# A change to a kernel

A Trainium2 kernel in Tile. Each change is traced through the code before it is run; then its result is given, and at the end why.

## The inputs

From the reference program:

~~~python
D_MODEL = 1024
BATCH = 1
SEQ = 512
DEPTH = 2
N_HEADS_A = 4
HEAD_DIM_A = 128
WIDTH_A = N_HEADS_A * HEAD_DIM_A
CONV_A = 4
CHUNK = 64
SSM_WIDTH = 512
SSM_GROUP = 16
N_GROUPS = SSM_WIDTH // SSM_GROUP
SSM_STATE = 64
D_IN_AB = 4 * WIDTH_A + 2 * N_HEADS_A + SSM_WIDTH
D_MIX_AB = WIDTH_A + SSM_WIDTH
POOL_WINDOWS = (2, 4, 8, 16)
POOL_GROUP = D_MODEL // len(POOL_WINDOWS)
MEM_LEN = 256
N_HEADS_X = 4
HEAD_DIM_X = D_MODEL // N_HEADS_X
D_FF = 2816
CONV_FFN = 3
RMS_EPS = 1e-6
N_EVEN = (DEPTH + 1) // 2
N_ODD = DEPTH // 2
kernel_name = "hybrid_deltanet_s5_pool_decoder"
~~~

The reference program's inputs, by name, type and shape:

~~~text
x: float32 [1, 512, 1024]
mem: float32 [1, 256, 1024]
norm_mix_g: float32 [2, 1024]
norm_xa_g: float32 [2, 1024]
norm_ffn_g: float32 [2, 1024]
norm_mem_g: float32 [1024]
norm_final_g: float32 [1024]
w_in_ab: float32 [1, 1024, 2568]
conv_qkv_a: float32 [1, 4, 1536]
a_log_a: float32 [1, 4]
dt_bias_a: float32 [1, 4]
onorm_g_a: float32 [1, 128]
ssm_lambda_re: float32 [1, 32, 64]
ssm_lambda_im: float32 [1, 32, 64]
ssm_b_re: float32 [1, 32, 64, 16]
ssm_b_im: float32 [1, 32, 64, 16]
ssm_c_re: float32 [1, 32, 16, 64]
ssm_c_im: float32 [1, 32, 16, 64]
ssm_d: float32 [1, 32, 16]
ssm_log_dt: float32 [1, 32]
w_glu_b: float32 [1, 512, 512]
b_glu_b: float32 [1, 512]
w_out_ab: float32 [1, 1024, 1024]
pool_w: float32 [1, 4, 256, 256]
pool_scale: float32 [1, 1024]
xa_wq: float32 [2, 1024, 1024]
xa_wkv: float32 [2, 1024, 2048]
xa_wo: float32 [2, 1024, 1024]
ffn_w_up: float32 [2, 1024, 5632]
ffn_conv: float32 [2, 3, 5632]
ffn_w_down: float32 [2, 2816, 1024]
~~~

## The kernel

This version passes the check below. Parts that the changes do not touch are left out, as marked.

~~~python
import math
from contextlib import ExitStack
import numpy as np
import concourse.bass as bass
import concourse.bacc as bacc
import concourse.tile as tile
from concourse import mybir
from concourse.bass_utils import run_bass_kernel_spmd
from concourse.masks import make_identity
F32 = mybir.dt.float32
F32R = mybir.dt.float32r
I32 = mybir.dt.int32
# ... lines 13 to 18 left out
MEM = 256
# ... lines 20 to 23 left out
EPS = 1e-6
# ... lines 25 to 32 left out
    SMALL[_n] = (_c, _w)
    _c += _w
NSMALL = _c
class Net:
    def __init__(self, tc, A, ctx):
        self.tc, self.nc, self.A = tc, tc.nc, A
        nc = self.nc
# ... lines 40 to 46 stand in the diff
        self.rp = P("rp", 2)
# ... lines 48 to 53 stand in the diff
        nc.scalar.dma_start(self.small, A["small"])
        self.ident = self.cp.tile([128, 128], F32, name="ident")
        make_identity(nc, self.ident)
        self.ones = self.cp.tile([128, 128], F32, name="ones")
        nc.gpsimd.memset(self.ones, 1.0)
    def sm(self, name, i=0, n=1):
        o, w = SMALL[name]
        return self.small[:, o + i : o + i + n]
    def nm(self, s):
        self.n += 1
        return f"{s}_{self.n}"
# ... lines 65 to 71 stand in the diff
    def _prep(self, i):
        nc = self.nc
        src = self.units[i]
        n = src.shape[1]
        raw = self.wp.tile([128, n], F32, tag="raw", bufs=3, name=self.nm("raw"))
        nc.sync.dma_start(raw, src)
        H = self.wp.tile([128, n], F32R, tag="wh", bufs=4, name=self.nm("wh"))
        L = self.wp.tile([128, n], F32R, tag="wl", bufs=4, name=self.nm("wl"))
        nc.scalar.copy(H, raw)
        nc.vector.tensor_tensor(L, raw, H.bitcast(F32), ALU.subtract)
# ... lines 82 to 92 left out
        mm(ps, wh, xh, start=start, stop=False)
        mm(ps, wh, xl, start=False, stop=False)
        mm(ps, wl, xh, start=False, stop=stop)
    def split_from(self, src, s="hl", shape=(128, T)):
        H = self.t(F32R, s + "h", shape)
        L = self.t(F32R, s + "l", shape)
        self.nc.scalar.copy(H, src)
        self.nc.vector.tensor_tensor(L, src, H.bitcast(F32), ALU.subtract)
        return H, L
    def rsqrt(self, v, n, s="rs"):
        nc = self.nc
        y = self.tiny(n, s)
        t = self.tiny(n, s + "t")
        hv = self.tiny(n, s + "v")
        nc.vector.tensor_scalar(y.bitcast(I32), v.bitcast(I32), 1, None, ALU.logical_shift_right)
        nc.vector.tensor_scalar(y.bitcast(I32), y.bitcast(I32), -1.0, float(0x5F3759DF), ALU.mult, ALU.add)
        nc.vector.tensor_scalar_mul(hv, v, -0.5)
        for _ in range(3):
            nc.vector.tensor_mul(t, y, y)
            nc.vector.tensor_mul(t, t, hv)
            nc.vector.scalar_tensor_tensor(y, t, 1.5, y, ALU.add, ALU.mult)
        return y
    def norm_begin(self, gname, gi, n=T):
        return dict(g=gname, gi=gi, n=n, hl=[], acc=None, cnt=0, last=None)
    def norm_tile(self, N, x, split=True, hl=None):
# ... lines 118 to 121 left out
        if split:
            g = self.sm(N["g"], N["gi"] * KT + k)
            H, L = hl or (self.t(F32R, "xh", (128, n)), self.t(F32R, "xl", (128, n)))
            nc.scalar.activation(H, x, AF.Copy, scale=g)
            nc.vector.scalar_tensor_tensor(L, x, g, H.bitcast(F32), ALU.mult, ALU.subtract)
            N["hl"].append((H, L))
# ... lines 128 to 137 left out
    def norm_end(self, N, eps=EPS, div=D):
        nc = self.nc
        nt = N["n"] // 128
        ps = self.psum("ss")
        for c in range(nt):
            nc.tensor.matmul(ps[:, c : c + 1], N["acc"][:, c * 128 : (c + 1) * 128], self.ones[:, 0:1], start=True, stop=True)
        v = self.tiny(nt, "ms")
        nc.vector.tensor_scalar(v, ps[:, :nt], 1.0 / div, eps, ALU.mult, ALU.add)
        N["r"] = self.rsqrt(v, nt)
        return N["r"]
    def row(self, r, cols, s="rB", sb=True):
        nc = self.nc
        ps = self.psum("row")
        for j, c in enumerate(cols):
            nc.tensor.matmul(ps[:, j * 128 : (j + 1) * 128], r[:, c : c + 1].to_broadcast([128, 128]), self.ident, start=True, stop=True)
# ... lines 153 to 156 left out
        nc.scalar.copy(B, ps[:, :n])
        return B
    def sel_const(self):
        self.sel = self.cp.tile([128, 32], F32R, name="sel")
        self.nc.vector.memset(self.sel.bitcast(F32), 0.0)
        for i in range(3):
            p = slice(32 * i, 32 * i + 32)
            self.nc.scalar.copy(self.sel[p, :], self.ident[p, p])
    def rows3(self, r, n):
        nc = self.nc
        v = nc.vector
        R = self.rp.tile([128, 128], F32, tag="R3", name=self.nm("R3"))
        v.memset(R, 0.0)
        t = self.tiny(n, "r3")
        part = lambda i: R[:, 32 * i : 32 * i + n]
        v.tensor_copy(part(0).bitcast(F32R), r)
        v.tensor_tensor(t, r, part(0), ALU.subtract)
        v.tensor_copy(part(1).bitcast(F32R), t)
        v.tensor_tensor(part(2).bitcast(F32R), t, part(1), ALU.subtract)
        ps = self.psum("R3")
        nc.tensor.transpose(ps[:, :128], R, self.ident)
        RT = self.rp.tile([128, 128], F32R, tag="RT", name=self.nm("RT"))
        nc.scalar.copy(RT, ps[:, :128])
        return RT
    def rowr(self, RT, cols):
        ps = self.psum("row")
        for j, c in enumerate(cols):
            self.nc.tensor.matmul(ps[:, j * 128 : (j + 1) * 128], self.sel[:, c : c + 1].to_broadcast([128, 128]), RT, start=True, stop=True)
        return ps
    def kv(self, out):
        nc = self.nc
        N = self.norm_begin("g_mem", 0, MEM)
        for q in range(2):
            H4, L4 = (self.zp.tile([128, 4, MEM], F32R, tag="z", name=self.nm("mz")) for _ in range(2))
# ... lines 191 to 197 left out
        r = rB = None
        for m in range(KT):
            w = self.w()
            ps = self.psum("kp")
            for k in range(KT):
                sl = slice(k * 128, (k + 1) * 128)
                self.mm3(ps[:, :MEM], (w[0][:, sl], w[1][:, sl]), N["hl"][k], k == 0, k == KT - 1)
                if k == 3 or (k == 7 and m != 1):
                    yield
# ... lines 207 to 211 left out
            if m == 1:
                rB = self.row(r, (0, 1))
# ... lines 214 to 216 left out
            for mm, pp in todo:
                if mm % 2 == 0:
                    tmp, H2, L2 = (self.t(d, q, (128, 2, MEM)) for d, q in ((F32, "kt"), (F32R, "kh"), (F32R, "kl")))
                e = mm % 2
                nc.vector.tensor_tensor(tmp[:, e, :], pp[:, :MEM], rB, ALU.mult)
                nc.scalar.copy(H2[:, e, :], tmp[:, e, :])
                nc.vector.tensor_tensor(L2[:, e, :], tmp[:, e, :], H2[:, e, :].bitcast(F32), ALU.subtract)
                ks.append((H2[:, e, :], L2[:, e, :]))
            if m == 1:
                yield
        for nb in range(2):
            pss = [self.psum("vp") for _ in range(2)]
            for q in range(4):
                w = self.w()
                for kk in range(2):
# ... lines 232 to 237 left out
                    if k < 7:
                        yield
            for mt in range(2):
                H = self.t(F32R, "vh")
                L = self.t(F32R, "vl")
                nc.scalar.activation(H, pss[mt], AF.Copy, scale=r[:, mt : mt + 1])
                nc.vector.scalar_tensor_tensor(L, pss[mt], r[:, mt : mt + 1], H.bitcast(F32), ALU.mult, ALU.subtract)
                vs.append((H, L))
            yield
    def attention(self, x, N, kv, after):
# ... lines 248 to 259 left out
        def S(h):
# ... lines 261 to 281 left out
            for c in range(4):
                pp = ptok[h][c // 2][:, c % 2, :]
# ... lines 284 to 316 left out
    def proj_residual(self, x, hl, after, lead, stages):
# ... lines 318 to 338 left out
        for m in range(lead, KT):
            part(m, 0, n)
            yield
    def ffn(self, l, x, N, after):
        nc = self.nc
        rB = None
        hid = []
        def up(j, half):
            return self.proj_ps(N)
        def taps(j, half, ps):
            h = self.t(F32, "h")
            nc.vector.tensor_tensor(h, ps, rB, ALU.mult)
# ... lines 351 to 353 left out
            nc.scalar.activation(a, h, AF.Copy, scale=cw(2))
            nc.vector.scalar_tensor_tensor(a[:, 1:], h[:, : T - 1], cw(1), a[:, 1:], ALU.mult, ALU.add)
            nc.vector.scalar_tensor_tensor(a[:, 2:], h[:, : T - 2], cw(0), a[:, 2:], ALU.mult, ALU.add)
            if half == 0:
                nc.scalar.activation(a, a, AF.Silu)
            return a
        def join(g, v):
            nc.vector.tensor_tensor(g, g, v, ALU.mult)
            hid.append(self.split_from(g, "f"))
        for gi, (j0, j1) in enumerate(GROUPS):
            hid.clear()
            for j in range(j0, j1):
                p0 = up(j, 0)
                if rB is None:
                    r = self.norm_end(N)
                    p1 = up(j, 1)
                    rB = self.row(r, range(4))
# ... lines 371 to 379 left out
    def pool_mixer(self, x, N, bg):
        nc = self.nc
        ws = [self.w(), self.w()]
        def mm(m):
            gi, e = m // 2, m % 2
            w = ws[gi // 2]
            ps = self.psum("pl")
# ... lines 387 to 392 left out
        self.run(bg, 3)
        rB = self.row(r, range(4))
        order = (0, 1, 6, 7, 4, 5, 2, 3)
        for m in order:
# ... lines 397 to 401 left out
            nc.vector.tensor_tensor(z, pss[m], rB, ALU.mult)
            cur, sh = z, 1
            while sh < win:
# ... lines 405 to 407 left out
                nc.scalar.copy(s[:, :sh], cur[:, :sh])
# ... lines 409 to 411 left out
            nc.vector.scalar_tensor_tensor(d, cur, 1.0 / win, z, ALU.mult, ALU.subtract)
            nc.vector.scalar_tensor_tensor(x[m], d, self.sm("pool_scale", m), x[m], ALU.mult, ALU.add)
            self.run(bg, 2)
    def run(self, bg, n=None):
        while n is None or n > 0:
            if next(bg, bg) is bg:
                return
            if n is not None:
                n -= 1
# ... lines 421 to 427 left out
    def final(self, x, N, out):
        nc = self.nc
        rB = self.row(self.norm_end(N), range(4))
        for m in range(KT):
            o = self.t(F32, "fo")
            nc.vector.scalar_tensor_tensor(o, x[m], self.sm("g_final", m), rB, ALU.mult, ALU.mult)
            nc.sync.dma_start(out[m], o)
    def exp_tiny(self, x, n, em1=False):
        nc = self.nc
        v = nc.vector
        xc, k, r, p = (self.tiny(n, s) for s in ("ex", "ek", "er", "ep"))
        v.tensor_scalar(xc, x, -87.0, 87.0, ALU.max, ALU.min)
        v.tensor_scalar(k, xc, 1.4426950408889634, 12582912.0, ALU.mult, ALU.add)
        v.tensor_scalar(k, k, 12582912.0, None, ALU.subtract)
        v.scalar_tensor_tensor(r, k, -0.693359375, xc, ALU.mult, ALU.add)
        v.scalar_tensor_tensor(r, k, 2.12194440e-4, r, ALU.mult, ALU.add)
        v.tensor_scalar_mul(p, r, 1.0 / 5040)
        for c in (720.0, 120.0, 24.0, 6.0, 2.0, 1.0):
            v.scalar_tensor_tensor(p, p, 1.0 / c, r, ALU.add, ALU.mult)
        v.tensor_scalar(xc.bitcast(I32), k, 127.0, 8388608.0, ALU.add, ALU.mult)
        o = self.tiny(n, "eo")
        if em1:
            v.tensor_mul(o, p, xc)
            v.scalar_tensor_tensor(o, xc, -1.0, o, ALU.add, ALU.add)
        else:
            v.scalar_tensor_tensor(o, p, 1.0, xc, ALU.add, ALU.mult)
        return o
    def log1p_tiny(self, e, n):
        v = self.nc.vector
        s, z, p = (self.tiny(n, q) for q in ("ls", "lz", "lp"))
# ... lines 458 to 467 left out
    def dn_consts(self):
        nc = self.nc
        self.triu = self.cp.tile([128, 128], F32, name="triu")
        nc.gpsimd.memset(self.triu, 1.0)
        nc.gpsimd.affine_select(self.triu, self.triu, pattern=[[1, 128]], base=0, channel_multiplier=-1, compare_op=ALU.is_ge, fill=0.0)
# ... lines 473 to 477 left out
    def proj_ps(self, N):
        w = self.w()
        ps = self.psum("in")
        for k in range(KT):
            sl = slice(k * 128, (k + 1) * 128)
            self.mm3(ps, (w[0][:, sl], w[1][:, sl]), N["hl"][k], k == 0, k == KT - 1)
        return ps
    def scaled(self, ps, rB, s):
        h = self.t(F32, s)
        self.nc.vector.tensor_tensor(h, ps, rB, ALU.mult)
        return h
    def proj_in(self, N, rB, s):
        return self.scaled(self.proj_ps(N), rB, s), rB
    def conv_silu(self, h, ci):
        nc = self.nc
        a = self.t(F32, "cv")
        cw = lambda i: self.sm("conv", ci * 4 + i)
        nc.scalar.activation(a, h, AF.Copy, scale=cw(3))
        for sh in (1, 2, 3):
            nc.vector.scalar_tensor_tensor(a[:, sh:], h[:, : T - sh], cw(3 - sh), a[:, sh:], ALU.mult, ALU.add)
        nc.scalar.activation(a, a, AF.Silu)
        return a
    def sumsq(self, tiles, s):
        nc = self.nc
        ps = self.psum(s)
        for h, x in enumerate(tiles):
            sq = self.t(F32, "sq")
            nc.scalar.activation(sq, x, AF.Square)
            for c in range(4):
                nc.tensor.matmul(ps[:, h * 4 + c : h * 4 + c + 1], sq[:, c * 128 : (c + 1) * 128], self.ones[:, 0:1], start=True, stop=True)
        return ps
    def mixer0(self, N, kv_out):
        nc = self.nc
        v = nc.vector
        CS = [slice(c * 128, (c + 1) * 128) for c in range(4)]
        b3 = lambda t: t.rearrange("p (c s) -> p c s", c=4)
        wba = self.mp.tile([128, KT, 8], F32, name="wba")
        nc.scalar.dma_start(wba, self.A["wba"].rearrange("p (k c) -> p k c", c=8))
        wb = self.zp.tile([128, KT, 128], F32R, tag="z", name="wb")
# ... lines 517 to 522 stand in the diff
        rB = self.row(r, range(4))
        kT = [self.conv_silu(self.scaled(kps[h], rB, "k"), 4 + h) for h in range(2)]
        psb = self.psum("ba")
        for k in range(KT):
            for i in range(2):
# ... lines 528 to 535 stand in the diff
        bt = self.tiny(32, "bt").rearrange("p (c j) -> p c j", c=4)
        v.tensor_copy(bt, psb[:, :, 32:40])
        v.tensor_tensor(bt, bt, psb[:, :, 0:8], ALU.add)
        ba = self.mp.tile([128, 32], F32, name="ba")
        v.tensor_tensor(ba.rearrange("p (j c) -> p c j", c=4), bt, r.rearrange("p (c o) -> p c o", o=1).to_broadcast([128, 4, 8]), ALU.mult)
        z = self.tiny(16, "z")
        for h in range(4):
            v.tensor_scalar(z[:, h * 4 : h * 4 + 4], ba[:, 16 + h * 4 : 20 + h * 4], self.sm("dt_bias", h), None, ALU.add)
        ein = self.tiny(36, "ein")
        v.tensor_scalar_mul(ein[:, 0:16], ba[:, 0:16], -1.0)
        na = self.tiny(16, "na")
        v.tensor_scalar_mul(na, z, -1.0)
        v.tensor_tensor(ein[:, 16:32], z, na, ALU.min)
        v.tensor_copy(ein[:, 32:36], self.sm("a_log", 0, 4))
        eo = self.exp_tiny(ein, 36)
        beta = self.mp.tile([128, 16], F32, name="beta")
        v.tensor_scalar(beta, eo[:, 0:16], 1.0, None, ALU.add)
        v.reciprocal(beta, beta)
        lp = self.log1p_tiny(eo[:, 16:32], 16)
# ... lines 555 to 566 stand in the diff
        G3 = self.mp.tile([128, 48], F32, name="G3")
        v.tensor_copy(G3[:, 0:16], psg[:, 0:16])
# ... lines 569 to 591 stand in the diff
            d = self.t(F32, "dec")
            for c in range(4):
# ... lines 594 to 600 stand in the diff
            for c in range(4):
                nc.tensor.transpose(ps[:, CS[c]], vT[h][:, CS[c]], self.ident)
            x1 = self.t(F32, "bv")
            for c in range(4):
                hc = 4 * h + c
                nc.scalar.activation(x1[:, CS[c]], ps[:, CS[c]], AF.Copy, scale=beta[:, hc : hc + 1])
# ... lines 607 to 614 stand in the diff
        v.tensor_mul(sK, rk, beta)
        v.tensor_mul(sK, sK, eG)
        KhT, At, Kbg, Kbar = [], [], [], []
        Zin = self.zp.tile([128, 32, 32], F32, tag="z", name=self.nm("Zin"))
        nc.gpsimd.memset(Zin, 0.0)
        Kb = []
        def khat(h):
            ps = self.rowr(Rk, range(4 * h, 4 * h + 4))
            kh = self.t(F32, "kh")
            v.tensor_tensor(kh, kT[h], ps, ALU.mult)
            KhT.append(kh)
            ps = self.rowr(RG, range(16 + 4 * h, 20 + 4 * h))
            kb = self.t(F32, "kb")
            Kb.append(kb)
            v.tensor_tensor(kb, kh, ps, ALU.mult)
        def amat(h):
            ps = self.psum("At")
            for c in range(4):
                nc.tensor.matmul(ps[:, CS[c]], KhT[h][:, CS[c]], Kb[h][:, CS[c]], start=True, stop=True)
            a = self.t(F32, "At")
            v.tensor_tensor(a, ps, decT[h], ALU.mult)
            At.append(a)
            for b in range(4):
                o = Zin[32 * b : 32 * b + 32, :, 4 * h : 4 * h + 4]
                i = b3(a)[32 * b : 32 * b + 32, :, 32 * b : 32 * b + 32]
                nc.scalar.copy(o.rearrange("p t c -> p c t"), i)
        def ktok(h):
            ps = self.psum("kt")
            for c in range(4):
                nc.tensor.transpose(ps[:, CS[c]], kT[h][:, CS[c]], self.ident)
            x1 = self.t(F32, "kbg")
# ... lines 646 to 695 stand in the diff
                nc.tensor.matmul(ps[:, CS[c]], KhT[h][:, CS[c]], qT[h][:, CS[c]], start=True, stop=True)
            a = self.t(F32, "qk")
            v.tensor_tensor(a, ps, decT[h], ALU.mult)
            QK.append(a)
            ps = self.rowr(Rk, range(16 + 4 * h, 20 + 4 * h))
# ... lines 701 to 746 stand in the diff
                E = self.t(F32, "E")
                nc.gpsimd.tensor_tensor(b3(E), b3(At[h]), self.mk[:, lev : lev + 1, :].to_broadcast([128, 4, 128]), ALU.mult)
                ps = self.psum("Y")
                for c in range(4):
                    nc.tensor.matmul(ps[:, CS[c]], E[:, CS[c]], Xl[h][:, CS[c]], start=True, stop=True)
                Y = self.t(F32, "Y")
                nc.scalar.copy(Y, ps)
                Ys.append(Y)
            return Ys
        def Xstage(lev, Ys):
            for h in range(4):
                p2 = self.psum("Xu")
                for c in range(4):
                    nc.tensor.matmul(p2[:, CS[c]], Ys[h][:, CS[c]], Xu[h][:, CS[c]], start=True, stop=True)
                if lev == 0:
                    p1 = self.psum("Xl")
                    for c in range(4):
# ... lines 764 to 778 stand in the diff
            for c in range(4):
                nc.tensor.matmul(ps[:, CS[c]], Xu[h][:, CS[c]], bV[h][:, CS[c]], start=True, stop=True)
            a = self.t(F32, "U")
            nc.scalar.copy(a, ps)
            U.append(a)
            ps = self.psum("W")
            for c in range(4):
                nc.tensor.matmul(ps[:, CS[c]], Kbg[h][:, CS[c]], Xu[h][:, CS[c]], start=True, stop=True)
# ... lines 787 to 794 stand in the diff
            if c:
                self.run(bg, 1)
                pw = self.psum("wS")
                for h in range(4):
                    nc.tensor.matmul(pw[:, CS[h]], WT[h][:, CS[c]], S[:, CS[h]], start=True, stop=True)
                vn = self.t(F32, "vn")
                for h in range(4):
                    v.tensor_tensor(vn[:, CS[h]], U[h][:, CS[c]], pw[:, CS[h]], ALU.subtract)
                vns = [vn[:, CS[h]] for h in range(4)]
            else:
                vns = [U[h][:, CS[0]] for h in range(4)]
            self.run(bg, 1)
            if c < 3:
                pS = self.psum("S")
                for h in range(4):
                    nc.tensor.matmul(pS[:, CS[h]], Kbar[h][:, CS[c]], vns[h], start=True, stop=True)
# ... lines 811 to 813 left out
                else:
                    for h in range(4):
                        hc = 4 * h + c
                        v.scalar_tensor_tensor(Sn[:, CS[h]], S[:, CS[h]], eGL[:, hc : hc + 1], pS[:, CS[h]], ALU.mult, ALU.add)
            po = self.psum("o")
            for h in range(4):
                if c:
                    nc.tensor.matmul(po[:, CS[h]], S[:, CS[h]], qg[h][:, CS[c]], start=True, stop=False)
                nc.tensor.matmul(po[:, CS[h]], vns[h], QK[h][:, CS[c]], start=c == 0, stop=True)
# ... lines 823 to 831 stand in the diff
        m2 = self.tiny(16, "m2")
        v.tensor_mul(m2, c_, c_)
        v.tensor_tensor(m2, m2, pso[:, :16], ALU.mult)
# ... lines 835 to 841 stand in the diff
            ps = self.rowr(Ro, range(4 * h, 4 * h + 4))
            a = self.t(F32, "ya")
            v.scalar_tensor_tensor(a, oT[h], self.sm("onorm"), gs[h], ALU.mult, ALU.mult)
# ... lines 845 to 859 stand in the diff
        y = lambda s, n=16: self.tiny(n, s)
        j4 = lambda t: t.rearrange("p (j k) -> p j k", k=4)
        one = lambda t, k: j4(t)[:, :, k : k + 1].rearrange("p j o -> p (j o)")
        kv = self.cp.tile([128, 4], F32, name="kvec")
        for k in range(4):
            nc.gpsimd.memset(kv[:, k : k + 1], float(k + 1))
        kb = kv.rearrange("p (o k) -> p o k", o=1).to_broadcast([128, 16, 4])
        jb = lambda t: t.rearrange("p (j o) -> p j o", o=1).to_broadcast([128, 16, 4])
        dt = self.exp_tiny(self.sm("log_dt", 0, 16), 16)
# ... lines 869 to 872 left out
        em1 = self.exp_tiny(X4, 64, em1=True)
# ... lines 874 to 876 left out
        v.tensor_scalar(k, k, 12582912.0, None, ALU.subtract)
# ... lines 878 to 896 left out
        self.lp = lp = self.mp.tile([128, 3, 16, 5], F32, name="lp")
# ... lines 898 to 902 left out
        self.m4 = self.mp.tile([128, 16], F32, name="m4")
        v.tensor_scalar(self.m4, one(em1, 3), 1.0, None, ALU.add)
        rot = self.mp.tile([128, 2, 16], F32, name="rot")
# ... lines 906 to 932 left out
        self.bs = self.mp.tile([128, 2, 16, 4], F32, name="bs")
# ... lines 934 to 937 left out
        r16 = self.mp.tile([128, 2, 16], F32, name="r16s")
        q15 = lambda i: self.rQ[:, i, :, 15:16].rearrange("p j o -> p (j o)")
        g = nc.gpsimd
        ta, tb = (self.mp.tile([128, 16], F32, name=q) for q in ("r16a", "r16b"))
        g.tensor_tensor(ta, q15(0), rot[:, 0, :], ALU.mult)
        g.tensor_tensor(tb, q15(1), rot[:, 1, :], ALU.mult)
        g.tensor_tensor(r16[:, 0, :], ta, tb, ALU.subtract)
        g.tensor_tensor(ta, q15(0), rot[:, 1, :], ALU.mult)
# ... lines 946 to 951 stand in the diff
        tmp = self.mp.tile([128, 2, 16, n // 2], F32, name=s + "t")
        g.memset(T_[:, 0, :, 0:1], 1.0)
        g.memset(T_[:, 1, :, 0:1], 0.0)
        g.tensor_copy(T_[:, :, :, 1:2], r.rearrange("p q (j o) -> p q j o", o=1))
        m = 2
        while m < n:
            for o, cnt, base, mul in ((m, 1, m // 2, m // 2), (m + 1, m - 1, 1, m)):
                sh = [128, 16, cnt]
                A_, B_ = (T_[:, q, :, mul : mul + 1].to_broadcast(sh) for q in range(2))
                c_, s_ = (T_[:, q, :, base : base + cnt] for q in range(2))
                co, so = (T_[:, q, :, o : o + cnt] for q in range(2))
                t0, t1 = (tmp[:, q, :, :cnt] for q in range(2))
# ... lines 964 to 967 left out
                g.tensor_tensor(co, co, t0, ALU.subtract)
# ... lines 969 to 971 left out
    def ssm_weights(self, ut):
# ... lines 973 to 978 left out
        Bc = lambda q: bcz[:, q, :].rearrange("p (j o c) -> p j o c", j=4, o=1).to_broadcast(S4)
        Sc = lambda t: t.rearrange("p j (l o) -> p j l o", o=1).to_broadcast(S4)
        v4 = lambda t: t.rearrange("p (j l c) -> p j l c", j=4, l=4)
        def combo(out, a, sa, b, sb, sub):
            t = self.t(F32, "sw")
            g.tensor_tensor(out, a, sa, ALU.mult)
            g.tensor_tensor(v4(t), b, sb, ALU.mult)
            g.tensor_tensor(out, out, v4(t), ALU.subtract if sub else ALU.add)
        br, bi = Sc(self.bs[:, 0, js, :]), Sc(self.bs[:, 1, js, :])
# ... lines 988 to 995 stand in the diff
        g.tensor_tensor(v4(t), Bc(3), l_r, ALU.mult)
        g.tensor_tensor(cim[:, :, 1:5, :], Bc(2), l_n, ALU.mult)
        g.tensor_tensor(cim[:, :, 1:5, :], cim[:, :, 1:5, :], v4(t), ALU.subtract)
        z3 = lambda q: bcz[:, q, :].rearrange("p (j o c) -> p j o c", j=4, o=1)
        nc.scalar.copy(cre[:, :, 0:1, :], z3(2))
        nc.scalar.activation(cim[:, :, 0:1, :], z3(3), AF.Copy, scale=-1.0)
# ... lines 1002 to 1004 left out
        Pa = lambda q: self.rP[:, q, js, :].rearrange("p j (a o) -> p j a o", o=1).to_broadcast(S8)
        Qb = lambda q: self.rQ[:, q, js, :].rearrange("p j (o b) -> p j o b", o=1).to_broadcast(S8)
# ... lines 1007 to 1009 left out
        g.tensor_tensor(ct, ct, tt, ALU.subtract)
# ... lines 1011 to 1016 left out
        for src in (wr, wi):
            o = self.t(F32, "rep")
            nc.scalar.copy(v4(o), v4(src)[:, :, 3:4, :].to_broadcast(S4))
            rep.append(o)
        return dict(wr=wr, wi=wi, rep=rep, cre=cre, cim=cim, ct=ct, st=st)
    def ssm_stationary(self, W):
        nc = self.nc
        g = nc.gpsimd
        wr, wi, rep, cre, cim = (W[k] for k in ("wr", "wi", "rep", "cre", "cim"))
        w1 = []
        for src in (wr, wi):
            ps = self.psum("w1")
            for j in range(4):
                nc.tensor.transpose(ps[:, j * 128 : j * 128 + 128], src[:, j * 128 : j * 128 + 128], self.ident)
            o = self.t(F32, "w1")
            nc.scalar.copy(o, ps)
            w1.append(o)
        ps = self.psum("w3")
        for j in range(4):
            for q, (b, c) in enumerate(((rep[0], cre), (rep[1], cim))):
                nc.tensor.matmul(ps[:, j * 128 : j * 128 + 128], b[:, j * 128 : j * 128 + 128], c[:, j, 0:4, :], start=q == 0, stop=q == 1)
        w3 = self.t(F32, "w3", (128, 4, 128))
        g.memset(w3, 0.0)
        p3 = ps.rearrange("p (j c) -> p j c", j=4)
        for tau in range(4):
            r = slice(tau * 32, tau * 32 + 32)
            nc.scalar.copy(w3[r, :, tau * 32 :], p3[r, :, : 128 - tau * 32])
        W.update(w1=w1, w3=w3)
    def ssm_u(self, N, ut, rBp):
        nc = self.nc
        ps = self.proj_ps(N)
        U = self.t(F32, "su", (128, 4, 128))
        p4 = ps.rearrange("p (n q) -> p q n", q=4)
        for j in range(4):
            for tau in range(4):
                nc.scalar.copy(U[tau * 32 : tau * 32 + 32, j, :], p4[j * 32 : j * 32 + 32, tau, :])
        nc.vector.tensor_tensor(U, U, rBp.rearrange("p (o n) -> p o n", o=1).to_broadcast([128, 4, 128]), ALU.mult)
        return U
    def ssm_scan(self, ut, U, W):
        nc = self.nc
        v, g = nc.vector, nc.gpsimd
        ct, st = W["ct"], W["st"]
        f = lambda t: t.rearrange("p j n -> p (j n)")
        pv = []
        for q in range(2):
            ps = self.psum("V", (128, 4, 128))
            for j in range(4):
                nc.tensor.matmul(ps[:, j, :], W["w1"][q][:, j * 128 : j * 128 + 128], U[:, j, :], start=True, stop=True)
            pv.append(ps)
        S3 = (128, 4, 128)
        zr, zi, t0, t1 = (self.t(F32, "sz", S3) for _ in range(4))
        v.tensor_tensor(zr, pv[0], ct, ALU.mult)
        v.tensor_tensor(t0, pv[1], st, ALU.mult)
        v.tensor_tensor(zi, pv[1], ct, ALU.mult)
        v.tensor_tensor(t1, pv[0], st, ALU.mult)
        g.tensor_tensor(zr, zr, t0, ALU.add)
        g.tensor_tensor(zi, zi, t1, ALU.subtract)
        for j in range(4):
            m4 = self.m4[:, ut * 4 + j : ut * 4 + j + 1].to_broadcast([128, 128])
            v.tensor_tensor_scan(t0[:, j, :], m4, zr[:, j, :], 0.0, ALU.mult, ALU.add)
            v.tensor_tensor_scan(t1[:, j, :], m4, zi[:, j, :], 0.0, ALU.mult, ALU.add)
        xr, xi = zr, zi
        xr, xi = self.t(F32, "sx", S3), self.t(F32, "sx", S3)
        a, b = self.t(F32, "sa", S3), self.t(F32, "sb", S3)
        L = lambda t: t[:, :, 0:127]
        R = lambda t: t[:, :, 1:128]
        g.memset(xr[:, :, 0:1], 0.0)
        g.memset(xi[:, :, 0:1], 0.0)
        v.tensor_tensor(R(xr), L(t0), L(ct), ALU.mult)
        g.tensor_tensor(R(a), L(t1), L(st), ALU.mult)
        v.tensor_tensor(R(xi), L(t1), L(ct), ALU.mult)
        g.tensor_tensor(R(b), L(t0), L(st), ALU.mult)
        v.tensor_tensor(R(xr), R(xr), R(a), ALU.subtract)
        v.tensor_tensor(R(xi), R(xi), R(b), ALU.add)
        W.update(xr=xr, xi=xi)
    def ssm_out(self, ut, U, W):
        nc = self.nc
        v = nc.vector
        S3 = (128, 4, 128)
        xr, xi = W["xr"], W["xi"]
        py = self.psum("sy", S3)
        for j in range(4):
            nc.tensor.matmul(py[:, j, :], W["cre"][:, j, 1:5, :], xr[:, j, :], start=True, stop=False)
            nc.tensor.matmul(py[:, j, :], W["cim"][:, j, 1:5, :], xi[:, j, :], start=False, stop=False)
            nc.tensor.matmul(py[:, j, :], W["w3"][:, j, :], U[:, j, :], start=False, stop=True)
        Y = self.t(F32, "sY", S3)
        for j in range(4):
            d = self.sm("ssm_d", ut * 4 + j)
            v.scalar_tensor_tensor(Y[:, j, :], U[:, j, :], d, py[:, j, :], ALU.mult, ALU.add)
        o = self.t(F32, "sg")
        o4 = o.rearrange("p (n q) -> p q n", q=4)
        for j in range(4):
            for tau in range(4):
                nc.scalar.activation(o4[j * 32 : j * 32 + 32, tau, :], Y[tau * 32 : tau * 32 + 32, j, :], AF.Gelu_apprx_tanh)
        return o
    def glu(self, ys):
        nc = self.nc
        hl = [self.split_from(y, "gl") for y in ys]
        out = []
        for m in range(4):
            if m % 2 == 0:
                w = self.w()
            ps = self.psum("glu")
# ... lines 1120 to 1124 left out
            nc.vector.tensor_tensor(s, s, ys[m], ALU.mult)
            out.append(s)
        return out
def trunk(tc, A, out, ctx):
# ... lines 1129 to 1131 left out
    U = n.units
# ... lines 1133 to 1143 left out
    def load_x(N=None):
        x = []
        for k in range(KT):
            t = n.t(F32, "x")
            nc.sync.dma_start(t, A["xT"][k])
            x.append(t)
# ... lines 1150 to 1152 left out
    n.mp = ctx.enter_context(tc.tile_pool(name="mp", bufs=1))
# ... lines 1154 to 1156 left out
    with tc.tile_pool(name="mix", bufs=1) as n.pp:
        N = n.norm_begin("g_mix", 0)
# ... lines 1159 to 1161 left out
        kv = []
        ya, ys = n.mixer0(N, kv)
        yb = n.glu(ys)
        hl = [n.split_from(y, "mx") for y in ya + yb]
        x = load_x()
        N = n.norm_begin("g_xa", 0)
        for _ in n.proj_residual(x, hl, lambda m: n.norm_tile(N, x[m]), 3, (4, 6, 7, 8)):
            pass
    if True:
        for l in range(2):
            if l == 1:
                N = n.norm_begin("g_xa", 1)
                kv = []
                bg = n.kv(kv)
# ... lines 1176 to 1199 left out
    for nme, src in (("g_mix", "norm_mix_g"), ("g_xa", "norm_xa_g"), ("g_ffn", "norm_ffn_g"), ("g_mem", "norm_mem_g"), ("g_final", "norm_final_g")):
# ... lines 1201 to 1249 left out
~~~

## The check

Each version is built for the chip and then run in the instruction-level simulator with its race detector on. The run must end, and the outputs must be finite and agree with the reference within bounds. A version can fail by a data race, a semaphore race, a deadlock, NaN or inf, wrong values, a read of memory that it has not written, or a refusal by the build. The simulator fills memory that was never written with NaN and refuses most reads of bytes that still belong to an earlier tile. Tile gives a tile its slot at its first write; tiles of one tag take their slots in the order in which the code first writes them, while other ready work may be reordered; a deadlock over slots is found when the kernel is built. The race detector takes semaphore waits and drains, with what follows from them, as order. Queue order serves between TensorE's matmuls and transposes, except in the row-tile case below; on another engine it does not order a compute instruction's write after an earlier compute instruction's read, whatever the distance. It also counts as data races, when nothing orders them, two engines on one PSUM bank and 32-partition quadrant, reads included; two matmuls from different row tiles of one tiling mode into one bank and quadrant; and two Pool instructions in which different Q7 cores both read or both write the same 16 partitions, the cores being counted from each operand's start partition. A wait on an engine's compute instruction covers its earlier compute instructions. Most reads of SBUF or PSUM bytes last written under another tensor's name are refused, padding included.

## Change 1, to the kernel above

~~~diff
--- before.py
+++ after.py
@@ -40,7 +40,7 @@
         P = lambda name, bufs, **k: ctx.enter_context(tc.tile_pool(name=name, bufs=bufs, **k))
         self.cp = P("cp", 1)
         self.wp = P("wp", 1)
-        self.ap_ = P("ap", 60)
+        self.ap_ = P("ap", 57)
         self.sc = None
         self.tp = P("tp", 8)
         self.zp = P("zp", 4)
@@ -48,6 +48,7 @@
         self.ps = P("ps", 8, space=bass.MemoryType.PSUM)
         self.n = 0
         self.units = []
+        self.tset = "n"
         self.prepped = {}
         self.ui = 0
         self.small = self.cp.tile([128, NSMALL], F32, name="small")
@@ -65,7 +66,7 @@
     def t(self, dt=F32, s="t", shape=(128, T)):
         return self.ap_.tile(list(shape), dt, tag="a", name=self.nm(s))
     def tiny(self, n, s="y", dt=F32):
-        return self.tp.tile([128, n], dt, tag=f"n{n}", name=self.nm(s))
+        return self.tp.tile([128, n], dt, tag=f"{self.tset}{n}", name=self.nm(s))
     def psum(self, s="ps", shape=(128, 512)):
         return self.ps.tile(list(shape), F32, tag="ps", name=self.nm(s))
     LOOK = 2
@@ -517,6 +518,7 @@
         nc.gpsimd.memset(wb.bitcast(F32), 0.0)
         nc.scalar.copy(wb[:, :, 0:8], wba)
         v.tensor_tensor(wb[:, :, 32:40], wba, wb[:, :, 0:8].bitcast(F32), ALU.subtract)
+        bg = self.kv(kv_out)
         kps = [self.proj_ps(N)]
         r = self.norm_end(N)
         kps.append(self.proj_ps(N))
@@ -528,8 +530,7 @@
                 nc.tensor.matmul(psb, wb[:, k, :], N["hl"][k][i], start=k + i == 0, stop=k == KT - 1 and i == 1)
         bf = self.t(F32, "bf")
         nc.scalar.copy(bf, psb)
-        for h in (2, 3):
-            kT.append(self.conv_silu(self.scaled(self.proj_ps(N), rB, "k"), 4 + h))
+        kT.append(self.conv_silu(self.scaled(self.proj_ps(N), rB, "k"), 6))
         psb = self.psum("bt", (128, 4, 128))
         for c in range(4):
             nc.tensor.transpose(psb[:, c, :], bf[:, CS[c]], self.ident)
@@ -555,12 +556,20 @@
         g = self.tiny(16, "g")
         v.scalar_tensor_tensor(g, z, 0.0, lp, ALU.max, ALU.add)
         v.scalar_tensor_tensor(g.rearrange("p (h c) -> p h c", c=4), g.rearrange("p (h c) -> p h c", c=4), -1.0, eo[:, 32:36].rearrange("p (h o) -> p h o", o=1).to_broadcast([128, 4, 4]), ALU.mult, ALU.mult)
-        self.ssm_params()
+        kT.append(self.conv_silu(self.scaled(self.proj_ps(N), rB, "k"), 7))
         rBp = self.mp.tile([128, 128], F32, name="rBp")
         for tau in range(4):
             p = slice(tau * 32, tau * 32 + 32)
             nc.scalar.copy(rBp[p, :], rB.rearrange("p (n q) -> p q n", q=4)[p, tau, :])
-        us = [self.ssm_u(N, 0, rBp), self.ssm_u(N, 1, rBp)]
+        self.ssm_params()
+        us = [self.ssm_u(N, 0, rBp)]
+        ps = self.sumsq(kT, "ssk")
+        va = self.tiny(16, "ssk")
+        v.tensor_scalar(va, ps[:, :16], EPS, None, ALU.add)
+        rkG = self.mp.tile([128, 32], F32, name="rkG")
+        rk = rkG[:, 0:16]
+        v.tensor_copy(rk, self.rsqrt(va, 16))
+        us.append(self.ssm_u(N, 1, rBp))
         psg = self.psum("G")
         nc.tensor.matmul(psg[:, 0:16], self.triu, g, start=True, stop=True)
         nc.tensor.matmul(psg[:, 16:32], self.ones, g, start=True, stop=True)
@@ -569,23 +578,17 @@
         v.tensor_copy(G3[:, 32:48], psg[:, 16:32])
         v.tensor_tensor(G3[:, 16:32], G3[:, 32:48], G3[:, 0:16], ALU.subtract)
         G = G3[:, 0:16]
-        e3 = self.exp_tiny(G3, 48)
-        eG3 = self.mp.tile([128, 48], F32, name="eG3")
-        v.tensor_copy(eG3, e3)
-        eG, eGL = eG3[:, 0:16], eG3[:, 32:48]
-        ps = self.sumsq(kT, "ssk")
-        va = self.tiny(16, "ssk")
-        v.tensor_scalar(va, ps[:, :16], EPS, None, ALU.add)
-        rkG = self.mp.tile([128, 32], F32, name="rkG")
-        rk = rkG[:, 0:16]
-        v.tensor_copy(rk, self.rsqrt(va, 16))
-        v.tensor_copy(rkG[:, 16:32], eG)
-        us.append(self.ssm_u(N, 2, rBp))
         Gb = self.mp.tile([128, 32], F32, name="Gb")
         v.tensor_copy(Gb[:, 0:16], G)
         v.tensor_copy(Gb[:, 16:32], beta)
+        us.append(self.ssm_u(N, 2, rBp))
         RG = self.rows3(Gb, 32)
+        eG3 = self.mp.tile([128, 48], F32, name="eG3")
+        v.tensor_copy(eG3, self.exp_tiny(G3, 48))
+        eG, eGL = eG3[:, 0:16], eG3[:, 32:48]
+        v.tensor_copy(rkG[:, 16:32], eG)
         us.append(self.ssm_u(N, 3, rBp))
+        Rk = self.rows3(rkG, 32)
         decT = []
         for h in range(4):
             ps = self.rowr(RG, range(4 * h, 4 * h + 4))
@@ -594,7 +597,6 @@
                 v.tensor_scalar(d[:, CS[c]], ps[:, CS[c]], G[:, 4 * h + c : 4 * h + c + 1], 0.0, ALU.subtract, ALU.min)
             nc.scalar.activation(d, d, AF.Exp)
             decT.append(d)
-        sw = {0: self.ssm_weights(0)}
         bV, vT = [], []
         def vtr(h):
             ps = self.psum("vt")
@@ -607,8 +609,6 @@
             bV.append(x1)
         def vproj(h):
             vT.append(self.conv_silu(self.scaled(self.proj_ps(N), rB, "v"), 8 + h))
-        vproj(0)
-        Rk = self.rows3(rkG, 32)
         sK = self.mp.tile([128, 16], F32, name="sK")
         sKb = self.mp.tile([128, 16], F32, name="sKb")
         v.tensor_mul(sKb, rk, eG3[:, 16:32])
@@ -646,50 +646,44 @@
             x2 = self.t(F32, "kbar")
             for c in range(4):
                 hc = 4 * h + c
-                v.tensor_scalar_mul(x1[:, CS[c]], ps[:, CS[c]], sK[:, hc : hc + 1])
+                nc.scalar.activation(x1[:, CS[c]], ps[:, CS[c]], AF.Copy, scale=sK[:, hc : hc + 1])
                 nc.scalar.activation(x2[:, CS[c]], ps[:, CS[c]], AF.Copy, scale=sKb[:, hc : hc + 1])
             Kbg.append(x1)
             Kbar.append(x2)
-        khat(0)
-        khat(1)
-        vproj(1)
-        khat(2)
-        khat(3)
-        amat(0)
-        amat(1)
-        vproj(2)
-        amat(2)
-        amat(3)
-        for d in decT:
-            nc.gpsimd.tensor_tensor(b3(d), b3(d), self.triu.rearrange("p (o s) -> p o s", o=1).to_broadcast([128, 4, 128]), ALU.mult)
-        ktok(0)
-        ktok(1)
-        Zt = self.zp.tile([128, 32, 32], F32, tag="z", name=self.nm("Zt"))
-        v.transpose(Zt.rearrange("p t s -> p (t s)"), Zin.rearrange("p t m -> p (t m)"))
-        X = self.zp.tile([128, 32, 32], F32, tag="z", name=self.nm("X"))
-        nc.gpsimd.memset(X, 0.0)
-        nc.gpsimd.memset(X.rearrange("p t s -> p (t s)")[:, ::33], 1.0)
-        tmp = self.zp.tile([128, 1024], F32, tag="z", name=self.nm("Xt"))
-        for s in range(31):
-            n, q = 31 - s, s + 1
-            tv = tmp[:, : n * q].rearrange("p (a b) -> p a b", b=q)
-            v.tensor_tensor(tv, Zt[:, s + 1 :, s : s + 1].to_broadcast([128, n, q]), X[:, s : s + 1, 0:q].to_broadcast([128, n, q]), ALU.mult)
-            v.tensor_tensor(X[:, s + 1 :, 0:q], X[:, s + 1 :, 0:q], tv, ALU.subtract)
-        XT = tmp.rearrange("p (s t) -> p s t", s=32)
-        nc.scalar.copy(XT.rearrange("p s t -> p t s"), X)
-        Du = Zin
-        v.transpose(Du.rearrange("p t m -> p (t m)"), X.rearrange("p t s -> p (t s)"))
-        Dl = Zt
-        v.transpose(Dl.rearrange("p s m -> p (s m)"), XT.rearrange("p s t -> p (s t)"))
-        vproj(3)
-        ktok(2)
-        ktok(3)
-        vtr(0)
-        vtr(1)
-        qT = []
+        def invert():
+            Zt = self.zp.tile([128, 32, 32], F32, tag="z", name=self.nm("Zt"))
+            v.transpose(Zt.rearrange("p t s -> p (t s)"), Zin.rearrange("p t m -> p (t m)"))
+            X = self.zp.tile([128, 32, 32], F32, tag="z", name=self.nm("X"))
+            nc.gpsimd.memset(X, 0.0)
+            nc.gpsimd.memset(X.rearrange("p t s -> p (t s)")[:, ::33], 1.0)
+            tmp = self.zp.tile([128, 1024], F32, tag="z", name=self.nm("Xt"))
+            for s in range(31):
+                n, q = 31 - s, s + 1
+                tv = tmp[:, : n * q].rearrange("p (a b) -> p a b", b=q)
+                v.tensor_tensor(tv, Zt[:, s + 1 :, s : s + 1].to_broadcast([128, n, q]), X[:, s : s + 1, 0:q].to_broadcast([128, n, q]), ALU.mult)
+                v.tensor_tensor(X[:, s + 1 :, 0:q], X[:, s + 1 :, 0:q], tv, ALU.subtract)
+                yield
+            XT = tmp.rearrange("p (s t) -> p s t", s=32)
+            nc.scalar.copy(XT.rearrange("p s t -> p t s"), X)
+            v.transpose(Zin.rearrange("p t m -> p (t m)"), X.rearrange("p t s -> p (t s)"))
+            v.transpose(Zt.rearrange("p s m -> p (s m)"), XT.rearrange("p s t -> p (s t)"))
+            D_ = (Zin, Zt)
+            for h in range(4):
+                for lst, src, e in ((Xl, D_[1], 0), (Xu, D_[0], 1)):
+                    xx = self.t(F32, "X")
+                    nc.gpsimd.memset(xx, 0.0)
+                    for b in range(4):
+                        o = b3(xx)[32 * b : 32 * b + 32, :, 32 * b : 32 * b + 32]
+                        i = src[32 * b : 32 * b + 32, :, 4 * h : 4 * h + 4].rearrange("p j c -> p c j")
+                        if e:
+                            nc.scalar.copy(o, i)
+                        else:
+                            v.tensor_copy(o, i)
+                    lst.append(xx)
+        Xl, Xu = [], []
+        qT, QK, qg, gs = [], [], [], []
         def qproj(h):
             qT.append(self.conv_silu(self.scaled(self.proj_ps(N), rB, "q"), h))
-        QK, qg = [], []
         def qk(h):
             ps = self.psum("qk")
             for c in range(4):
@@ -701,46 +695,63 @@
             a = self.t(F32, "qg")
             v.tensor_tensor(a, qT[h], ps, ALU.mult)
             qg.append(a)
-        qproj(0)
-        vtr(2)
-        vtr(3)
-        qproj(1)
-        self.ssm_stationary(sw[0])
-        qproj(2)
-        qk(0)
-        self.ssm_scan(0, us[0], sw[0])
-        sw[1] = self.ssm_weights(1)
-        qproj(3)
-        qk(1)
-        gs = []
         def gproj(h):
             a = self.scaled(self.proj_ps(N), rB, "gt")
             nc.scalar.activation(a, a, AF.Silu)
             gs.append(a)
+        sw, ys = {}, []
+        inv = invert()
+        vproj(0)
+        khat(0)
+        khat(1)
+        sw[0] = self.ssm_weights(0)
+        vproj(1)
+        amat(0)
+        amat(1)
+        khat(2)
+        khat(3)
+        vproj(2)
+        amat(2)
+        amat(3)
+        for d in decT:
+            nc.gpsimd.tensor_tensor(b3(d), b3(d), self.triu.rearrange("p (o s) -> p o s", o=1).to_broadcast([128, 4, 128]), ALU.mult)
+        self.run(inv, 4)
+        vproj(3)
+        ktok(0)
+        ktok(1)
+        self.run(inv, 5)
+        qproj(0)
+        ktok(2)
+        ktok(3)
+        sw[1] = self.ssm_weights(1)
+        self.run(inv, 5)
+        qproj(1)
+        self.ssm_stationary(sw[0])
+        vtr(0)
+        vtr(1)
+        self.run(inv, 5)
+        qproj(2)
+        vtr(2)
+        vtr(3)
+        self.run(inv, 5)
+        qproj(3)
+        qk(0)
+        self.ssm_scan(0, us[0], sw[0])
+        self.run(inv, 5)
         gproj(0)
+        qk(1)
+        self.ssm_stationary(sw[1])
+        sw[2] = self.ssm_weights(2)
+        self.run(inv)
+        gproj(1)
         qk(2)
         qk(3)
-        ys = [self.ssm_out(0, us[0], sw[0])]
+        ys.append(self.ssm_out(0, us[0], sw[0]))
+        gproj(2)
         psq = self.sumsq(qT, "ssq")
         ssq = self.mp.tile([128, 16], F32, name="ssq")
         v.tensor_scalar(ssq, psq[:, :16], EPS, None, ALU.add)
-        gproj(1)
-        self.ssm_stationary(sw[1])
-        gproj(2)
         gproj(3)
-        Xl, Xu = [], []
-        for h in range(4):
-            for lst, src, e in ((Xl, Dl, 0), (Xu, Du, 1)):
-                xx = self.t(F32, "X")
-                nc.gpsimd.memset(xx, 0.0)
-                for b in range(4):
-                    o = b3(xx)[32 * b : 32 * b + 32, :, 32 * b : 32 * b + 32]
-                    i = src[32 * b : 32 * b + 32, :, 4 * h : 4 * h + 4].rearrange("p j c -> p c j")
-                    if e:
-                        nc.scalar.copy(o, i)
-                    else:
-                        v.tensor_copy(o, i)
-                lst.append(xx)
         def Ystage(lev):
             Ys = []
             for h in range(4):
@@ -764,15 +775,14 @@
                         nc.tensor.matmul(p1[:, CS[c]], Xu[h][:, CS[c]], Ys[h][:, CS[c]], start=True, stop=True)
                     v.tensor_tensor(Xl[h], Xl[h], p1, ALU.subtract)
                 v.tensor_tensor(Xu[h], Xu[h], p2, ALU.subtract)
-        bg = self.kv(kv_out)
         Ys = Ystage(0)
         self.ssm_scan(1, us[1], sw[1])
         Xstage(0, Ys)
-        self.run(bg, 2)
+        self.run(bg, 1)
         Ys = Ystage(1)
-        self.run(bg, 2)
+        self.run(bg, 1)
         Xstage(1, Ys)
-        self.run(bg, 2)
+        self.run(bg, 1)
         U, WT = [], []
         for h in range(4):
             ps = self.psum("U")
@@ -787,8 +797,9 @@
             a = self.t(F32, "W")
             nc.scalar.copy(a, ps)
             WT.append(a)
-        sw[2] = self.ssm_weights(2)
         ys.append(self.ssm_out(1, us[1], sw[1]))
+        self.ssm_stationary(sw[2])
+        sw[3] = self.ssm_weights(3)
         oT = [self.t(F32, "oT") for _ in range(4)]
         S = None
         for c in range(4):
@@ -823,9 +834,7 @@
             for h in range(4):
                 nc.scalar.copy(oT[h][:, CS[c]], po[:, CS[h]])
             S = Sn if c < 3 else S
-        self.ssm_stationary(sw[2])
         self.ssm_scan(2, us[2], sw[2])
-        sw[3] = self.ssm_weights(3)
         pso = self.sumsq(oT, "sso")
         c_ = self.rsqrt(ssq, 16)
         v.tensor_scalar_mul(c_, c_, 128.0 ** -0.5)
@@ -835,7 +844,9 @@
         v.tensor_scalar(m2, m2, 1.0 / 128, EPS, ALU.mult, ALU.add)
         ro = self.rsqrt(m2, 16)
         v.tensor_mul(ro, ro, c_)
-        self.run(bg, 6)
+        self.run(bg, 3)
+        self.ssm_stationary(sw[3])
+        self.run(bg, 3)
         Ro = self.rows3(ro, 16)
         ya = []
         for h in range(4):
@@ -845,15 +856,13 @@
             v.tensor_tensor(a, a, ps, ALU.mult)
             ya.append(a)
         ys.append(self.ssm_out(2, us[2], sw[2]))
-        self.run(bg, 6)
-        self.ssm_stationary(sw[3])
+        self.ssm_scan(3, us[3], sw[3])
         self.run(bg, 4)
-        self.ssm_scan(3, us[3], sw[3])
-        self.run(bg, 6)
         ys.append(self.ssm_out(3, us[3], sw[3]))
         self.run(bg)
         return ya, ys
     def ssm_params(self):
+        self.tset = "q"
         nc = self.nc
         v = nc.vector
         lr, li = self.sm("lam_re", 0, 16), self.sm("lam_im", 0, 16)
@@ -946,6 +955,7 @@
         g.tensor_tensor(tb, q15(1), rot[:, 0, :], ALU.mult)
         g.tensor_tensor(r16[:, 1, :], ta, tb, ALU.add)
         self.rP = self.rot_powers(r16, 8, "rP")
+        self.tset = "n"
     def rot_powers(self, r, n, s):
         g = self.nc.gpsimd
         T_ = self.mp.tile([128, 2, 16, n], F32, name=s)
@@ -988,8 +998,8 @@
         wr, wi = self.t(F32, "wbr"), self.t(F32, "wbi")
         combo(v4(wr), Bc(0), br, Bc(1), bi, True)
         combo(v4(wi), Bc(0), bi, Bc(1), br, False)
-        cre = self.pp.tile([128, 4, 5, 32], F32, tag="cre", bufs=1, name=self.nm("cre"))
-        cim = self.pp.tile([128, 4, 5, 32], F32, tag="cim", bufs=1, name=self.nm("cim"))
+        cre = self.pp.tile([128, 4, 5, 32], F32, tag="cre", bufs=2, name=self.nm("cre"))
+        cim = self.pp.tile([128, 4, 5, 32], F32, tag="cim", bufs=2, name=self.nm("cim"))
         l_r, l_i, l_n = (Sc(self.lp[:, q, js, 1:5]) for q in range(3))
         combo(cre[:, :, 1:5, :], Bc(2), l_r, Bc(3), l_i, True)
         t = self.t(F32, "swn")
~~~

### Trace

1. Hunks, in order.
 - `ap` bufs 60 → 57: tag "a", which every `self.t` uses.
 - `tset` added: the tag of `tiny` becomes n16/q16 and so on. `ssm_params` sets "q", and "n" again at its end.
 - `bg = self.kv(kv_out)` is made earlier.
 - The projection of k head 3 moves to after `g`. `sumsq(kT)`, `rk`, `Gb`, `eG3` and `Rk` move among the `ssm_u` calls.
 - `ssm_weights(0)` and `vproj(0)` move down.
 - `Kbg` is scaled by ScalarE instead of VectorE.
 - The inversion becomes a generator, `invert()`. It runs in pieces and ends by writing the eight `Xl`/`Xu` tiles.
 - The main sequence is rewritten: `sw[1]`, `sw[2]`, `ssm_stationary` and `ssm_scan` move, and the X tiles come before `gproj(1)`.
 - Fewer `run(bg, …)` steps come early. `cre`/`cim` go to bufs=2.

2. Does the moved `bg` run earlier? A generator's body starts at its first `next`, and the first `self.run(bg, 1)` still follows `Ystage(0)`. Nothing moves.

3. Does `self.w()` still meet its units in order? Before: k0–k3, u0–u3, v0–v3, q0–q3, g0–g3, then kv. After: k0, k1, k2, k3, then `ssm_u` 0–3, v0–v3, q0–q3, g0–g3, kv. The order is the same, so the unchanged unit list still matches.

4. Tags of `tiny`. From `g` to the `psg` matmuls, n16 gains va, y, t and hv: four on eight slots. `z`, `lp` and `eo` are read before that. `exp_tiny(G3, 48)` is copied into `eG3` at once. The q tags keep the many tiles of `ssm_params` off n16, so this closes.

5. Are the moved reads written first? `rkG[:, 0:16]` and `rkG[:, 16:32]` are written before `Rk = self.rows3(rkG, 32)`. `Gb` is written in full before `RG`. `Xl, Xu = [], []` is bound before `inv` is first advanced, so the closure finds both. `n, q` inside `invert` are local. `nc.scalar.activation(x1…, ps…, AF.Copy, scale=sK…)` is ScalarE reading PSUM, which is legal by the Trainium skill's PSUM page.

6. Tag "z", four slots of 4 KiB: `Zin`, `Zt`, `X` and `tmp` fill it, and `wb` was released before `X`. The mz tiles of `kv` come after `self.run(inv)`. This closes.

7. Space. `ap` gives back 3 × 2048 = 6144 B. `cre` and `cim` add 2 × 4·5·32·4 = 5120 B. q16 adds 8 × 64 = 512 B, and q64 seems to replace n64. The printed growth is about zero; the rest of the total cannot be formed.

8. Does `cre` for `sw[2]` wait on a reader placed later? With two slots it needs the matmuls of `ssm_out(0)`, three calls on. Those matmuls do not read `sw[2]`. The version before the change had the same reach with one slot (`sw[1]` before `ssm_out(0)`), so the reach by itself is no cycle. It does depend on whether tag "a" lets `gproj(1)` and `qk` go on.

9. Tag "a" has 57 slots of 2 KiB. The question is how many tiles must be live at once. First, where are the 16 `N["hl"]` tiles? `norm_tile` takes them from `self.t` unless `hl` is given; the caller's lines are left out. Sizes decide: before the change `ap` is 120 KiB, `wp` is (3+4+4) × 4 = 44 KiB and `zp` is 16 KiB, 180 KiB in sum. The Trainium skill's SBUF page gives about 208 KiB usable, so another 32 KiB would not fit beside them. They are in "a", and `gproj(3)` reads them last.

10. The count on the passing code, as a test, at the `cv` tile of its `qproj(3)`: hl 16, us 4, decT 3, KhT 3, bV 4, At 4, Kbg 4, Kbar 4, qT with h and cv 5, QK 1, qg 1, w3/xr/xi 3, sw1 (wr, wi, two rep, and ct, st if they are in "a") 6. That is 58 of 60. The X tiles come there only after `gproj(3)`, when the 16 hl tiles are free. The method agrees with a passing build close to its limit.

11. The same count after the change, at `gt` of `gproj(1)`:
 - hl 16 (g2 and g3 still to come).
 - us 4 (`ssm_out(0)` reads us[0] when it writes Y, a later "a" tile).
 - decT 2 and KhT 2 (for `qk(2)`, `qk(3)`).
 - bV, Kbg, Kbar, At: 16. At waits for `E`; bV and Kbg wait for the final `Xu`; Kbar waits for the recurrence.
 - Xl, Xu: 8.
 - qT 4 (`sumsq(qT)` comes later and writes `sq`).
 - QK 2, qg 2, gs 1, and the new tile 1.
 - sw1: two w1, w3, ct, st = 5.
 - sw2: wr, wi, two rep, ct, st = 6.
 Sum: 16+4+4+16+8+4+4+2+5+6 = 69. The w3, xr and xi of `sw[0]` are left out as possibly released early. If ct and st lived elsewhere it would still be 65.

12. Can a scheduler free any of these by reordering? A tile is freed after its last reader. Each reader above either writes an "a" tile that the code first writes later, or depends on one: `sq`, `E`, `Y`, `U`, `W`, `sz`, `qk`, `vn`. The w1 transposes of `sw[2]` fill PSUM slots that also come later in tag order, behind banks evacuated into later "a" tiles. Tiles of one tag are first written in code order, so none can go ahead.

13. Where does it first block? Perhaps already at `h` of `qproj(2)`: hl 16, us 4, decT 4, KhT 4, vT/bV 4, At 4, Kbg 4, Kbar 4, qT with h 3, sw0 (two w1, w3, ct, st) 5, sw1 6 = 58 on 57 slots. That depends on ct and st being in "a". If they are not, the fill comes by the X tiles. On either reading the 58th tile waits for readers that wait for it.

14. The remaining places: rotating `cre`/`cim` and cutting the inversion into pieces leave dependencies that Tile tracks, so no unordered access shows. The operands of the moved work are unchanged in value.

15. Weighing. The one fault found is tag "a": at least 65 tiles must be live on 57 slots, because `Xl`/`Xu` and `sw[2]` now come before the hl tiles are free. It does not depend on a schedule and is met while the kernel is built. The doubt lies in the unprinted home of hl, which the sizes settle. The forecast is a deadlock over slots.

Verdict before the run: it deadlocks (chance of passing: 11 in 100).

### Result

The version deadlocked.

~~~text
DeadlockException: Deadlock detected!
Tile tt_341_1899 (needed by I-1901, InstTensorTensor from kernel.py::1023) is waiting for a slot of tag 'a' of pool 'ap' (bufs=57); all of that tag's slots are held by At_205_1202, At_207_1213, At_223_1291, At_225_1302, bv_281_1595, bv_283_1605, bv_291_1664, bv_293_1674, ct_262_1498, ct_338_1893, cv_246_1438, cv_273_1555, cv_289_1653, cv_299_1722, dec_165_1029, dec_167_1040, gt_318_1823, kbar_237_1371, kbar_240_1386, kbar_249_1450, kbar_252_1465, kbg_236_1370, kbg_239_1385, kbg_248_1449, kbg_251_1464, qg_303_1740, qg_322_1838, qk_301_1733, qk_320_1831, rB_53_312, st_263_1499, st_339_1894, su_1 [cut]
If the tiles on a line above must be live at the same time, raise bufs= for their tag or give some of them another tag.
  line 1255, in kernel: with tile.TileContext(nc, schedule_with_timeline_sim=True) as tc, ExitStack() as ctx:
~~~

## Trying a fix

Steps 9, 11 and 12 found the fault. tt_341 of ssm_weights(2) waits before any X tile; the printed holders of the 57 slots include At, bv, kbg, kbar and cv, and the list is cut. The repair must hold sw[2] and the X tiles until gproj(3) frees hl.

~~~diff
--- before.py
+++ after.py
@@ -742,15 +742,16 @@
         qk(1)
         self.ssm_stationary(sw[1])
-        sw[2] = self.ssm_weights(2)
-        self.run(inv)
+        self.run(inv, 2)
         gproj(1)
+        psq = self.sumsq(qT, "ssq")
+        ssq = self.mp.tile([128, 16], F32, name="ssq")
+        v.tensor_scalar(ssq, psq[:, :16], EPS, None, ALU.add)
         qk(2)
         qk(3)
         ys.append(self.ssm_out(0, us[0], sw[0]))
         gproj(2)
-        psq = self.sumsq(qT, "ssq")
-        ssq = self.mp.tile([128, 16], F32, name="ssq")
-        v.tensor_scalar(ssq, psq[:, :16], EPS, None, ALU.add)
         gproj(3)
+        self.run(inv)
+        sw[2] = self.ssm_weights(2)
         def Ystage(lev):
             Ys = []
~~~

About 53 tiles are live after ssm_stationary(sw[1]). The earlier sumsq lets the four qT tiles go, so gproj(3) is reached near 54. With hl and rB gone, X and sw[2] bring about 51, and Ystage(0) about 56. ssm_scan(1) may then wait for Xstage(0), which writes no new "a" tile. The risks are the background tiles of kv, the unprinted temporaries, and a race that the deadlock hid. Chance of passing: 66 in 100.

The patched version deadlocked.

~~~text
DeadlockException: Deadlock detected!
Tile w3_328_1863 (needed by I-1864, InstMemset from kernel.py::1050) is waiting for a slot of tag 'a' of pool 'ap' (bufs=57); all of that tag's slots are held by At_205_1202, At_207_1213, At_223_1291, At_225_1302, bv_281_1595, bv_283_1605, bv_291_1664, bv_293_1674, ct_262_1498, cv_246_1438, cv_273_1555, cv_289_1653, cv_299_1722, dec_165_1029, dec_167_1040, gt_318_1823, kbar_237_1371, kbar_240_1386, kbar_249_1450, kbar_252_1465, kbg_236_1370, kbg_239_1385, kbg_248_1449, kbg_251_1464, kh_209_1224, kh_213_1238, qg_303_1740, qg_322_1838, qk_301_1733, qk_320_1831, rB_53_312, st_263_1499, su_121_739 [cut]
If the tiles on a line above must be live at the same time, raise bufs= for their tag or give some of them another tag.
  line 1256, in kernel: with tile.TileContext(nc, schedule_with_timeline_sim=True) as tc, ExitStack() as ctx:
~~~

### A second try, on top of the first

The first patch fell short: its sumsq came too early. w3_328 belongs to ssm_stationary(sw[1]), before the moved lines. The list is cut after su_121, but At, bv, kbar, kbg, cv 16, dec, kh, qg, qk 8, ct, st, gt, rB 4, su 4, hl 16 and w1 2 give 50; sx 2 and w3 of sw[0] likely join. The kh_209 and kh_213 now held show the rest: PSUM tiles go in code order, so ssq, waiting for an "sq" tile behind w3_328, keeps back the matmuls of qk(2), qk(3) and ssm_out(0), which free kh, sx and the old w3. The first run had those out of the way. A repair has to put ssm_out(0) directly behind the stationary, ahead of sumsq; its matmuls need no "a" tile and free three.

~~~diff
--- before.py
+++ after.py
@@ -742,12 +742,12 @@
         qk(1)
         self.ssm_stationary(sw[1])
-        self.run(inv, 2)
-        gproj(1)
+        ys.append(self.ssm_out(0, us[0], sw[0]))
         psq = self.sumsq(qT, "ssq")
         ssq = self.mp.tile([128, 16], F32, name="ssq")
         v.tensor_scalar(ssq, psq[:, :16], EPS, None, ALU.add)
+        self.run(inv, 2)
+        gproj(1)
         qk(2)
         qk(3)
-        ys.append(self.ssm_out(0, us[0], sw[0]))
         gproj(2)
         gproj(3)
~~~

The sy matmuls need only a PSUM slot, so sx and the old w3 go: 54 tiles, 55 with w3_328. sY and sg reach at most 56, sq about 56, and then qT tiles go as qk(2) and qk(3) take theirs; gproj(3) is met near 54. The margin is one slot. The later stages, with eight X tiles, sw[2] and the tiles of kv, were counted near 56 on partly unprinted lines and remain the main risk, beside a race still hidden. Chance of passing: 66 in 100.

The patched version passed the check.

The run confirms the order and cures the fault for the check; the patched version was not run on a chip. It gives up the overlap of `Xl`/`Xu` and `sw[2]` with the g projections. In the second try "At, bv, kbar, kbg, cv 16" is 20, so "give 50" is 54, 57 with its three. "must hold" and "directly behind" were sufficient, not shown necessary. The kv counts rested on left-out lines.

## Why change 1 failed

By the text of the check, tiles of one tag are first written in code order, and that holds for "a" and for "ps" alike. A tile never gets a slot if every slot's holder awaits a reader that writes a later "a" tile, depends on one, or writes a PSUM tile behind one whose own input still waits for a slot. Before the change `ssm_weights(2)` stood after U and W and the X tiles after `gproj(3)`. Change 1 put `ssm_weights(2)` ahead of `gproj(1)`, where the hl, At, bv, kbg and kbar tiles, among others, still await readers that come later, so tt_341 finds all 57 slots held.

On a chip. The build stops while the instructions are being ordered, so no program exists and nothing reaches a chip.

The trace in hindsight. The forecast was right; steps 9 to 12 reached the cause, and the message settles that ct and st are in "a".

Step 12, "none can go ahead", is false: no kh tile is held in the first message, so the `qk(2)` and `qk(3)` matmuls, which write only PSUM, likely ran early. The first try's run bears this out: with `sumsq` put before them, kh_209 and kh_213 are held. Step 11's "KhT 2" is then 0, and it omits `rB`: 68, not 69.

Step 10's "58 of 60" omits `rB` too: 59 by its own list.

Step 13's "58 on 57 slots" at `qproj(2)` did not block there; the other reading, X tiles, does not apply, since ct and st are in "a". The block is in `ssm_weights(2)`, before any X tile, so the `Xl`/`Xu` that step 15 names play no part in it.

Step 8's "three calls on" is five: `run(inv)`, `gproj(1)`, `qk(2)`, `qk(3)`, `ssm_out(0)`. Its last sentence is likely false too: the matmuls of `ssm_out(0)`, which write only PSUM, likely ran before `gproj(1)` had its "a" tile.

The home of the hl tiles rested on left-out lines.

To carry over. When calls are reordered and `bufs` is cut on a tag shared by nearly all tiles, count the tiles still awaiting a later reader at each first write, long-lived ones such as `rB` included. Let matmuls that write only PSUM run ahead as far as free banks allow, but not past an earlier PSUM tile of the same tag whose own input still waits for a slot.
